# A change to a kernel

A Trainium2 kernel in raw Bass. Each change is traced through the code before it is run; then its result is given, and at the end why.

## The inputs

From the reference program:

~~~python
D_MODEL = 1024
BATCH = 1
SEQ = 256
DEPTH = 1
HEAD_DIM = 64
BLK = 128
NEG_INF = -1e30
SWA_WINDOW = 128
A_Q_HEADS = 4
A_KV_HEADS = 2
A_GROUP = A_Q_HEADS // A_KV_HEADS
A_COLS = (A_Q_HEADS + 2 * A_KV_HEADS) * HEAD_DIM
DILATED_PAIRS = ((128, 1), (512, 4), (2048, 16))
B_N_GROUPS = len(DILATED_PAIRS)
B_HEADS_PER_GROUP = 4
B_HEADS = B_N_GROUPS * B_HEADS_PER_GROUP
B_COLS = 3 * B_HEADS * HEAD_DIM
SEQ_ALIGN = BLK * max(d for _, d in DILATED_PAIRS)
C_HEADS = 8
C_NOPE = 64
C_ROPE = 32
C_V = 64
Q_LORA = 256
KV_LORA = 128
ROPE_THETA = 10000.0
C_COLS = Q_LORA + KV_LORA + C_ROPE
N_IN = A_COLS + B_COLS + C_COLS
D_MIX = A_Q_HEADS * HEAD_DIM + B_HEADS_PER_GROUP * HEAD_DIM + C_HEADS * C_V
N_BUCKETS = 32
MAX_DISTANCE = 2048
N_BIAS_HEADS = A_Q_HEADS + B_HEADS
N_GROUPS = 4
EXPERTS_PER_GROUP = 8
N_EXPERTS = N_GROUPS * EXPERTS_PER_GROUP
TOP_K = 2
D_EXPERT = 256
ROW_BLK = 256
DEEPNORM_ALPHA = (2 * DEPTH) ** 0.25
DEEPNORM_BETA = (8 * DEPTH) ** -0.25
def setup_inputs(seed=0):
    out = dict(first_inputs(seed))
    for name, value in second_inputs(seed + 1).items():
        if name != "x":
            out[name + "_2"] = value
    return out
def setup_inputs(seed=0):
    import zlib
    import numpy as np
    out = dict(_drawn_inputs(seed))
    spreads = {}
    factors = {'sinks': 7.357,
     'rel_bias': 2.99,
     'mla_q_norm': 4.641,
     'b_route_group': 4.45,
     'gqa_q_norm_2': 8.0,
     'gqa_k_norm_2': 8.0,
     'mem_norm_2': 8.0,
     'diff_lambda_2': 2.882,
     'diff_subln_2': 8.0,
     'b_route_expert': 2.982}
    for name, (base, spread) in spreads.items():
        noise = np.random.default_rng([zlib.crc32(name.encode()), seed]).standard_normal(out[name].shape)
        drawn = base * np.exp(spread * noise) if base else spread * noise
        out[name] = __import__('jax').numpy.asarray(drawn.astype(out[name].dtype))
    for name, factor in factors.items():
        out[name] = (out[name] * factor).astype(out[name].dtype)
    return out
~~~

## The kernel

This version passes the check below. Parts that the changes do not touch are left out, as marked.

~~~python
import math
from contextlib import ExitStack
import numpy as np
import concourse.bass as bass
from concourse import mybir
F32 = mybir.dt.float32
BF16 = mybir.dt.bfloat16
F32R = mybir.dt.float32r
I32 = mybir.dt.int32
ALU = mybir.AluOpType
ACT = mybir.ActivationFunctionType
X = mybir.AxisListType.X
P = 128
T = 256
D = 1024
KC = D // P
COLS = 256
SLOT = KC * COLS
RING = 12
NEG = -1.0e30
LOW = -3.0e38
HD = 64
A_HEADS, B_HEADS, B_GROUPS, C_HEADS = 4, 4, 3, 8
DILATIONS = (1, 4, 16)
C_QK, C_NOPE, C_ROPE = 96, 64, 32
Q_LORA, KV_LORA = 256, 128
C_COLS = Q_LORA + KV_LORA + C_ROPE
A_COLS, B_COLS = 512, 2304
N_BUCKETS = 32
BIAS_HEADS = A_HEADS + B_HEADS * B_GROUPS
VALS = 3 * P - 1
GROUPS, PER_GROUP = 4, 8
EXPERTS = GROUPS * PER_GROUP
# ... lines 34 to 36 left out
AT_ONCE = 4
PLACES = P // AT_ONCE
BUNCHES = EXPERTS // AT_ONCE
# ... lines 40 to 50 left out
CONST = {}
# ... lines 52 to 55 left out
N_CONST = _at
def constants():
# ... lines 58 to 67 left out
    own = inv[p % 16][:, None]
# ... lines 69 to 77 left out
    c["cos_c"], c["sin_c"] = np.cos(ang).reshape(P, -1), np.sin(ang).reshape(P, -1)
    c["places"] = np.broadcast_to(t[None, :], (P, T))
    c["first32"] = np.broadcast_to(EXPERTS - np.arange(EXPERTS)[None, :], (P, EXPERTS))
# ... lines 81 to 87 stand in the diff
                     * f(N_BUCKETS - exact)).astype(np.int32)
    bucket = np.where(d < exact, d, np.minimum(large, N_BUCKETS - 1))
    of_bucket = (bucket[None, :] == np.arange(N_BUCKETS)[:, None]).astype(f)
    seen = np.zeros((BIAS_HEADS, VALS), bool)
    seen[:A_HEADS] = (dist >= 0) & (dist <= P - 1)
    for g, dil in enumerate(DILATIONS):
        at = A_HEADS + g * B_HEADS
# ... lines 95 to 103 left out
for _l in range(LAYERS):
    ITEMS += [f"in{_l}_{n}" for n in LOAD_ORDER2] + [f"out{_l}_{s}" for s in range(4)]
ITEM = {name: n for n, name in enumerate(ITEMS)}
HALF_SLOTS = ((1, 2, 3, 5), (6, 7, 0, 4))
DOWN_SLOTS = (8, 9, 10, 11)
# ... lines 109 to 116 stand in the diff
    return (n - FIRST_EXPERT) % RING if n < FIRST2 else (n - FIRST2) % MIXERS_RING
def all_loaded(n):
    return 16 * sum(PIECES.get(ITEMS[m], 1) for m in range(n + 1) if slot_of(m) == slot_of(n))
TAKEN_BY_DVE = ("bias", "xt2", "y1", "logit", "logitT", "rank", "swap")
# ... lines 121 to 133 stand in the diff
    for n, s in enumerate(steps):
        turns.append((fill[n * len(fill) // 12:(n + 1) * len(fill) // 12], s))
    turns[-1][0].extend([("mt", 0), ("mt", 1)])
# ... lines 137 to 140 left out
    jobs = [("y1", s, tt) for s, tt in Y_ORDER]
# ... lines 142 to 145 left out
    for l in range(LAYERS):
        jobs = [("xt2", l, tt, half) for tt in range(2) for half in range(2)]
# ... lines 148 to 154 left out
        tiles = [[6, 7], [8, 15], [16, 12], [13], [14], [17, 9], [18], [20], [19], [10], [22], [21], [23], [11], [], []]
        before, behind = ([[] for _ in range(len(steps) + 2)] for _ in range(2))
        before[0].append(("swap", l, 5))
        for n, own in enumerate(tiles):
# ... lines 159 to 172 left out
JOBS = [job for jobs, _ in TURNS for job in jobs]
JOB = {job: n for n, job in enumerate(JOBS)}
BY_DVE = [job[0] in TAKEN_BY_DVE for job in JOBS]
def taken(n):
    return sum(BY_DVE[m] == BY_DVE[n] for m in range(n + 1))
# ... lines 178 to 188 left out
def item_of(job):
    kind = job[0]
    if kind == "cnat":
        return ["c_q", "c_kv"]
    if kind == "tile1":
# ... lines 194 to 199 left out
    if kind in ("mk", "mv"):
# ... lines 201 to 203 left out
    if kind == "y2":
        return [f"out{job[1]}_{job[2]}"]
    return []
LAST_JOB = {}
for _n, _job in enumerate(JOBS):
# ... lines 209 to 214 stand in the diff
    _what = _job if _job[0] in OF_TILES else _job[:-1] if _job[0] in OF_ITEMS else None
    if _what and _what not in SPLITS:
        SPLITS.append(_what)
SPLIT = {what: n for n, what in enumerate(SPLITS)}
# ... lines 219 to 221 left out
def users(split):
    what = SPLITS[split]
    return [JOB[what]] if what[0] in OF_TILES else [JOB[what + (tt,)] for tt in range(2)]
def freed_by(split):
    before = [UNIT_OWNER[u - UNITS] for u, owner in enumerate(UNIT_OWNER) if owner == split and u >= UNITS]
# ... lines 227 to 230 left out
OPENING = [SPLIT[("tile1", 0)]] + [SPLIT[("tile2", l, 0)] for l in range(LAYERS)]
# ... lines 232 to 251 left out
MIX_PARTS = [[(4, 8), (0, 3), (3, 4)]] + [[(0, 6), (6, 8)]] * LAYERS
# ... lines 253 to 256 left out
def build(nc, ins, out):
    ctx = ExitStack()
    with ctx:
        def sb(name, shape, dt=F32):
            return ctx.enter_context(nc.sbuf_tensor(name, shape, dt))
        def sem(name):
            return ctx.enter_context(nc.semaphore(name))
# ... lines 264 to 273 left out
        const = sb("const", [P, N_CONST])
        x_nat = sb("x_nat", [P, 2 * D])
        tiles = sb("tiles", [P, TILES2 * T])
        v_nat = sb("v_nat", [P, 2048])
        q_c = sb("q_c", [P, C_HEADS * T])
        k_c = sb("k_c", [P, C_HEADS * T])
        v_c = sb("v_c", [P, 1024])
        bias = sb("bias", [P, BIAS_HEADS * T])
# ... lines 282 to 286 left out
        causal_b = sb("causal_b", [P, P], BF16)
# ... lines 288 to 290 left out
        router = router_w[:, :].rearrange("p (k n) -> p k n", k=KC)
        flags = sb("flags", [P, 2 * (ROUNDS - 1) * BUNCHES + 2], I32)
        psum = ctx.enter_context(nc.psum_tensor("psum", [P, 8, 512], F32))
        def bank(n):
            return psum[:, n, :]
        def c_(name):
            a, b = CONST[name]
            return const[:, a:b]
        ident, swap, headsum, before = c_("ident"), c_("swap"), c_("headsum"), c_("before")
        slots = ring[:, :].rearrange("p (s k n) -> p s k n", s=RING, k=KC)
        x2 = x_nat[:, :].rearrange("p (t d) -> p t d", t=2)
# ... lines 302 to 307 stand in the diff
            wide = P if SPLITS[n][0] in OF_TILES else COLS
            a = units_before(n) % UNITS * KC * P
# ... lines 310 to 316 stand in the diff
        qc3 = q_c[:, :].rearrange("p (h t) -> p h t", h=C_HEADS)
        kc3 = k_c[:, :].rearrange("p (h t) -> p h t", h=C_HEADS)
        vc3 = v_c[:, :].rearrange("p (t n) -> p t n", t=2)
        bias3 = bias[:, :].rearrange("p (h t) -> p h t", h=BIAS_HEADS)
# ... lines 321 to 324 left out
        post_row = bias[:, 0:2048].rearrange("p (n d) -> p n d", n=2)
        vec_rows = q_c[:, 1024:1024 + P]
        c_nat = mixT[:, 0:2 * C_COLS].rearrange("p (t n) -> p t n", t=2)
        c_qT = mixT[:, 832:832 + 512].rearrange("p (k t) -> p k t", k=2)
        c_kvT = mixT[:, 1344:1600]
        rope_t = mixT[:, 1600:2048]
        qc_nat = probs[:, 0:1536].rearrange("p (t n) -> p t n", t=2)
        w_uq = tiles[:, 10 * T:10 * T + 1536].rearrange("p (k n) -> p k n", k=2)
        w_ukv = tiles[:, 5 * T:5 * T + 1024]
        mem_nat = tiles[:, 4096:6144].rearrange("p (t d) -> p t d", t=2)
        mem4 = tiles[:, 4096:6144].rearrange("p (t k q) -> p t k q", t=2, k=KC)
        memT = [a[:, :].rearrange("p (k t) -> p k t", k=KC) for a in (xT, k_c)]
        mem_k = v_c[:, :].rearrange("p (l n t) -> p l n t", l=LAYERS, n=2)
        mem_v = v_nat[:, 1024:2048].rearrange("p (l t n) -> p l t n", l=LAYERS, t=2)
        places4 = tiles[:, 0:256].rearrange("p (t e s) -> p t e s", t=2, e=AT_ONCE)
        places2 = tiles[:, 0:256].rearrange("p (t s) -> p t s", t=2)
# ... lines 341 to 360 left out
        sink = col(A_HEADS)
        route_b = col(1)
# ... lines 363 to 369 left out
        lam_p = v_nat[:, 1024:1280]
# ... lines 371 to 374 left out
        unseen_sb, bias_sb = probsT[0:BIAS_HEADS, 512:512 + VALS], probsT[0:BIAS_HEADS, 1024:1024 + VALS]
# ... lines 376 to 396 left out
        cnt_b, more_f, scan = rcol(BUNCHES), rcol(56), rcol(56)
        any_more = rcol(1)
        ones = rcol(P)
# ... lines 400 to 408 stand in the diff
        p_act, p_dve = sem("p_act"), sem("p_dve")
        setup = sem("setup")
        c_sums, c_rstd, c_scaled = sem("c_sums"), sem("c_rstd"), sem("c_scaled")
        qc_roped, kc_roped = sem("qc_roped"), sem("kc_roped")
        scores, maxed, exped = sem("scores"), sem("maxed"), sem("exped")
        normed, turned, turned_out = sem("normed"), sem("turned"), sem("turned_out")
        o_ready, o_out = sem("o_ready"), sem("o_out")
        mem_sum, mem_scaled = sem("mem_sum"), sem("mem_scaled")
        ln_var, ln_rstd, ln_done = sem("ln_var"), sem("ln_rstd"), sem("ln_done")
        route_dif, route_exp, route_m, route_x = sem("route_dif"), sem("route_exp"), sem("route_m"), sem("route_x")
        chosen_done, routed = sem("chosen_done"), sem("routed")
        placed, gathered_ready, gathered_out = sem("placed"), sem("gathered_ready"), sem("gathered_out")
        back_ready, back_out = sem("back_ready"), sem("back_out")
        gu_half = sem("gu_half")
        gu_ready, gate_exped, hidden_done = sem("gu_ready"), sem("gate_exped"), sem("hidden_done")
        hT_ready, hT_out = sem("hT_ready"), sem("hT_out")
        y_ready, y0_out, y1_out, summed = sem("y_ready"), sem("y0_out"), sem("y1_out"), sem("summed")
        more_in, more_down_in, more_used = sem("more_in"), sem("more_down_in"), sem("more_used")
        moe_done = sem("moe_done")
        x_scaled = sem("x_scaled")
        y_sum, y_rstd, x_done = sem("y_sum"), sem("y_rstd"), sem("x_done")
        lam_sum, lam_exp = sem("lam_sum"), sem("lam_exp")
        sigmoid = sem("sigmoid")
        roped, squared, gate_silu, gated = sem("roped"), sem("squared"), sem("gate_silu"), sem("gated")
        o_squared, sub_done, k_copied = sem("o_squared"), sem("sub_done"), sem("k_copied")
        router_in, latent_in = sem("router_in"), sem("latent_in")
        highs, lows = sem("highs"), sem("lows")
        x_highs, x_lows, mix_highs, mix_lows = sem("x_highs"), sem("x_lows"), sem("mix_highs"), sem("mix_lows")
        act_chain, dve_chain, moe_chain = sem("act_chain"), sem("dve_chain"), sem("moe_chain")
        stored = sem("stored")
# ... lines 439 to 449 left out
        def _(sp):
            def source(name):
                w_in, w_out = ins["w_in"][0], ins["w_out"][0]
                def k_rows(w, a, b):
                    return w[:, a:b].rearrange("(k p) n -> p k n", p=P)
                if name == "c_q":
# ... lines 456 to 461 stand in the diff
                    at = A_COLS + 768 * "qkv".index(name[2]) + 256 * int(name[3])
                    return k_rows(w_in, at, at + 256)
                if name[:5] == "w_out":
                    s = int(name[5])
                    return k_rows(w_out, 256 * s, 256 * s + 256)
                if name[:4] == "mem_":
                    at = 256 * "kv".index(name[4])
                    return k_rows(ins["w_mem_kv_2"][int(name[5])], at, at + 256)
                if name[:2] == "in":
                    l, n = int(name[2]), int(name[4:])
                    return k_rows(ins["w_in_2"][l], 256 * n, 256 * n + 256)
                l, s = int(name[3]), int(name[5])
# ... lines 474 to 487 stand in the diff
                else:
                    sp.wait_ge(p_ready, LAST_JOB[ITEMS[n]] + 1)
            def load_bunch(b, first):
                for k in FIRST_BUNCH if first else HALF_SLOTS[0] + HALF_SLOTS[1] + DOWN_SLOTS:
# ... lines 492 to 500 left out
                    elif k == MIXERS_RING:
                        sp.wait_ge(p_ready, JOB[("y1", 3, 1)] + 1)
                    if k in DOWN_SLOTS:
                        w = ins["w_expert_down"][0, bass.ds(b * AT_ONCE + DOWN_SLOTS.index(k), 1)]
                        sp.dma_start(ring[:, k * SLOT:(k + 1) * SLOT],
                                     w.rearrange("o (p k) n -> p (o k n)", p=P)).then_inc(loaded[k], 16)
                    else:
                        half = int(k in HALF_SLOTS[1])
                        rows = slice(4 * half, 4 * half + 4)
                        for m, name in enumerate(("w_expert_gate", "w_expert_up")):
                            w = ins[name][0, bass.ds(b * AT_ONCE + HALF_SLOTS[half].index(k), 1)]
# ... lines 512 to 560 stand in the diff
            sp.wait_ge(routed, 1)
            some = sp.value_load(flags[0:1, 112:113], min_val=0, max_val=1)
            with sp.If(some):
                with sp.Fori(0, ROUNDS - 1) as r:
                    with sp.Fori(0, BUNCHES) as g:
                        flag = sp.value_load(flags[0:1, bass.ds(r * BUNCHES + g, 1)], min_val=0, max_val=1)
                        with sp.If(flag):
                            n = sp.value_load(flags[0:1, bass.ds(r * BUNCHES + g + 56, 1)], min_val=0, max_val=55)
                            sp.wait_ge(y_ready, n * 2 + 2 * BUNCHES)
# ... lines 570 to 580 left out
            for n in range(FIRST2, len(ITEMS)):
                if n == FIRST2:
                    sp.wait_ge(gu_ready, BUNCHES)
# ... lines 584 to 587 left out
            for tt in range(2):
                sp.wait_ge(x_done, 2 * LAYERS - 1 + tt)
                sp.dma_start(out2[:, tt, :], x2[:, tt, :]).then_inc(stored, 16)
# ... lines 591 to 596 stand in the diff
            pool.wait_ge(ln_done, 2)
            for n, name in enumerate(("ln2_g", "ln2_b")):
                pool.dma_start(ln_row[:, n, :], ins[name][0].partition_broadcast(P)).then_inc(ln2_in, 16)
# ... lines 600 to 603 left out
        def _(pe):
            def arrived(name):
                pe.wait_ge(loaded[slot_of(ITEM[name])], all_loaded(ITEM[name]))
# ... lines 607 to 610 left out
            def turned_product(dst, job, phase):
                pe.wait_ge(lows, SPLIT[job] + 1)
                w = split_of(SPLIT[job])
                for k in range(KC):
                    if k in (0, 4) and SPLIT[job] == OPENING[phase]:
                        pe.wait_ge(x_lows, x_part(phase, len(X_PARTS[phase]) - 2 + k // 4))
# ... lines 617 to 619 left out
            def natural_product(dst, job, low, order, waits):
                pe.wait_ge(lows, SPLIT[job[:-1]] + 1)
                w = split_of(SPLIT[job[:-1]])
                own = slice(P * job[-1], P * job[-1] + P)
# ... lines 624 to 637 left out
            def slot(name):
                return slots[:, slot_of(ITEM[name])]
            def natural(dst, src, tt, w, a, b):
                for k in range(KC):
                    mm = pe.matmul(dst, src[:, k, P * tt:P * tt + P], w[:, k, a:b], start=(k == 0), stop=(k == KC - 1))
                return mm
# ... lines 644 to 648 left out
            def run(job, j):
                kind = job[0]
                dst = bank(6 + j % 2)
                if j >= 2:
                    if BY_DVE[j - 2]:
                        pe.wait_ge(p_dve, taken(j - 2))
                    else:
                        pe.wait_ge(p_act, taken(j - 2))
# ... lines 657 to 659 left out
                if kind == "vec":
                    pe.wait_ge(const_in, 16)
                    pe.wait_ge(vec_in, 16 * 10)
                    mm = pe.transpose(dst[:, 0:41], vec_rows[0:41, :], ident[0:41, 0:41])
                elif kind == "xt":
                    pe.wait_ge(x_in, 16)
                    pe.wait_ge(const_in, 16)
# ... lines 667 to 679 stand in the diff
                    from_act(("tile1", 3))
                    for tt in range(2):
                        mm = pe.transpose(dst[:, P * tt:P * tt + P], tile3[:, 3, P * tt:P * tt + P], ident)
# ... lines 683 to 801 left out
                        from_act(("tile1", tile))
# ... lines 803 to 819 left out
                        from_act(("tile1", 10 + 2 * g + 1))
# ... lines 821 to 863 left out
            def run_turn(step):
                kind, l, h = STEPS[step]
                pe.wait_ge(normed, step + 1)
                pr = probs[:, 1152 * (step % 2):1152 * (step % 2) + 1152]
                for m in range(T_JOBS[kind]):
# ... lines 869 to 872 left out
                    if kind in "AC":
                        at = [0, P, 2 * P]
                    elif kind == "B":
                        at = [P * m, 3 * P + T * m, 3 * P + T * m + P]
                    else:
                        at = [0, T, P, T + P]
# ... lines 879 to 920 left out
            def bunch(i, more, n):
# ... lines 922 to 1049 left out
        def _(act):
            chain = [0]
            def link(ins_):
                chain[0] += 1
                ins_.then_inc(act_chain, 1)
                act.wait_ge(act_chain, chain[0])
            act.preload_act_table_set("natural_log_exp_and_others")
            act.dma_start(bucket_sb[:, 0:VALS], ins["const_bucket"]).then_inc(table_in, 16)
            act.dma_start(rel_sb, ins["rel_bias"]).then_inc(table_in, 16)
            act.dma_start(unseen_sb, ins["const_unseen"]).then_inc(table_in, 16)
            def take(job, j):
                kind = job[0]
                src = bank(6 + j % 2)
                act.wait_ge(p_ready, j + 1)
                if kind == "vec":
# ... lines 1065 to 1071 stand in the diff
                    n = job[1]
                    q = n < 2 or 4 <= n < 10
                    op = act.activation(tile3[:, n, :], src[:, 0:T], ACT.Copy, scale=(HD ** -0.5 if q else 1.0))
# ... lines 1075 to 1101 left out
                elif kind == "mt":
                    k = job[1]
                    for l in range(LAYERS):
                        for c in range(2):
                            at = 16 + 8 * l + 2 * k + c
# ... lines 1107 to 1114 left out
                elif kind == "tile2":
                    l, n = job[1:]
                    if 12 <= n <= 15:
                        act.activation(sq_tile(n), src[:, 0:T], ACT.Square).then_inc(squared, 1)
                        at = (37 if n < 15 else 39) + l
# ... lines 1120 to 1144 left out
            def exps(step):
                kind, l, h = STEPS[step]
                act.wait_ge(maxed, step + 1)
                pr = probs[:, 1152 * (step % 2):1152 * (step % 2) + 1152]
# ... lines 1149 to 1152 left out
                b0 = s_first(step)
# ... lines 1154 to 1175 left out
                else:
                    s = bank(b0 % 3)
                    for tt in range(2):
                        op = act.activation(pr[:, T * tt:T * tt + T], s[:, T * tt:T * tt + T], ACT.Exp,
                                            bias=n_[:, tt:tt + 1], scale=HD ** -0.5, accum_out=s_[:, tt:tt + 1])
# ... lines 1181 to 1202 left out
            def layer_stats(n, tt):
                act.wait_ge(ln_var, 2 * n + tt + 1)
                inverse_root(ln_rs[:, tt:tt + 1], mv3[:, tt, 1:2], bias=eps5).then_inc(ln_rstd, 1)
# ... lines 1206 to 1214 left out
            def high(n):
                item = item_split(n)
# ... lines 1217 to 1230 stand in the diff
                    if phase:
                        act.wait_ge(gated, D_HEADS // 2 * phase)
                act.wait_ge(o_out, STEP[MIX_LAST[phase][part]] + 1)
                own = slice(*MIX_PARTS[phase][part])
                act.activation(a_high3[:, own, :], mix3[:, own, :], ACT.Copy).then_inc(mix_highs, 1)
# ... lines 1236 to 1241 left out
            def bunch(i):
# ... lines 1243 to 1248 left out
                act.activation(gate_e, bank(6)[:, 0:DE], ACT.Exp, scale=-1.0).then_inc(gate_exped, 1)
# ... lines 1250 to 1296 left out
                    if job == ("tile1", 0):
# ... lines 1298 to 1348 left out
        def _(dve):
            chain = [0]
            def link(ins_):
                chain[0] += 1
                ins_.then_inc(dve_chain, 1)
                dve.wait_ge(dve_chain, chain[0])
# ... lines 1355 to 1364 left out
            dve.memset(bucket_sb[:, VALS:VALS + 1], 0.0)
            dve.memset(zeros_b[:, :], 0.0).then_inc(setup, 1)
            dve.wait_ge(const_in, 16)
# ... lines 1368 to 1374 stand in the diff
                return dve.tensor_scalar(dst, dst, 1.0 / n, eps, ALU.mult, ALU.add)
            def lambda_sums():
                dve.wait_ge(small_in, 64)
# ... lines 1378 to 1383 left out
            def latent_sums():
                dve.wait_ge(p_act, taken(JOB[("cnat", 1)]))
# ... lines 1386 to 1419 left out
            def take(job, j):
# ... lines 1421 to 1448 left out
                elif kind == "swap":
# ... lines 1450 to 1460 left out
                    op.then_inc(p_dve, 1)
                    dve.wait_ge(p_dve, taken(j))
# ... lines 1463 to 1467 left out
            def exchange(l):
                dve.wait_ge(roped, rope_nth(l, 15))
                dve.wait_ge(p_act, taken(JOB[("vn", l, 16)]))
                link(dve.tensor_copy(tile3[0:HD, 16, :], tile3[HD:P, 15, :]))
                dve.tensor_copy(tile3[HD:P, 16, :], tile3[0:HD, 15, :]).then_inc(k_copied, 1)
            def maxes(step):
                kind, l, h = STEPS[step]
                par = step % 2
                m_, n_ = mx[:, 8 * par:8 * par + 8], nm[:, 4 * par:4 * par + 4]
                pr = probs[:, 1152 * par:1152 * par + 1152]
                b0 = s_first(step)
                if kind in "AB" and step >= 2:
                    dve.wait_ge(turned, t_first(step - 1))
                def biased(dst, s, b, m):
                    return dve.tensor_tensor_reduce(out=dst, in0=s, in1=b, scale=1.0, scalar=LOW, op0=ALU.add,
                                                    op1=ALU.max, accum_out=m)
# ... lines 1484 to 1491 stand in the diff
                    heads = A_HEADS + h
# ... lines 1493 to 1505 stand in the diff
                elif kind == "C":
                    dve.wait_ge(scores, b0 + 1)
                    s = bank(b0 % 3)
                    dve.tensor_reduce(m_[:, 0:1], s[:, 0:P], X, ALU.max)
                    link(dve.tensor_reduce(m_[:, 1:2], s[:, P:3 * P], X, ALU.max))
                    dve.tensor_scalar(n_[:, 0:2], m_[:, 0:2], -(C_QK ** -0.5), None, ALU.mult).then_inc(maxed, 1)
                elif kind == "D":
                    for tt in range(2):
                        dve.wait_ge(scores, b0 + tt + 1)
# ... lines 1515 to 1517 left out
                    dve.tensor_scalar(n_[:, 0:4], m_[:, 0:4], -(32 ** -0.5), None, ALU.mult).then_inc(maxed, 1)
                else:
                    dve.wait_ge(scores, b0 + 1)
                    link(dve.tensor_reduce(m_[:, 0:2], bank(b0 % 3).rearrange("p (m t) -> p m t", m=2), X, ALU.max))
                    dve.tensor_scalar(n_[:, 0:2], m_[:, 0:2], -(HD ** -0.5), None, ALU.mult).then_inc(maxed, 1)
            def norms(step):
# ... lines 1524 to 1526 left out
                pr = probs[:, 1152 * par:1152 * par + 1152]
# ... lines 1528 to 1644 left out
            def bunch(i, g, r):
# ... lines 1646 to 1651 left out
                else:
# ... lines 1653 to 1655 left out
                    else:
                        at = CONST["places"][0] + PLACES
# ... lines 1658 to 1701 left out
            def x_half(tt, half):
                return x2[:, tt, 512 * half:512 * half + 512]
            def summed_half(tt, half):
# ... lines 1705 to 1717 stand in the diff
                dve.tensor_tensor(mix_low3[:, own, :], mix3[:, own, :], as_f32(a_high3[:, own, :]), ALU.subtract
                                  ).then_inc(mix_lows, 1)
            def silu(l, n):
# ... lines 1721 to 1725 left out
            def sub_norm(l, n):
                dve.wait_ge(p_act, taken(JOB[("hso", l, n)]))
# ... lines 1728 to 1736 left out
            def gained(l, m, tt):
                if (m, tt) == (0, 0):
                    dve.wait_ge(post_in, 32)
                dve.wait_ge(p_act, taken(JOB[("y2", l, m, tt)]))
                own = slice(COLS * m, COLS * m + COLS)
                return dve.tensor_tensor(y_nat[:, tt, own], y_nat[:, tt, own], post_row[:, l, own], ALU.mult)
            def end_layer(l, tt):
                dve.wait_ge(p_act, taken(JOB[("y2", l, 3, tt)]))
# ... lines 1745 to 1751 left out
            for jobs, what in TURNS:
                if what in STEP:
                    step = STEP[what]
                    if step == 0:
                        dve.wait_ge(bias_in, 16)
                    if not opens(step):
                        norms(step - 1)
                    maxes(step)
                    if not opens(step) and not opens(step - 1) and STEPS[step - 2][0] != "D":
                        outs(step - 2)
# ... lines 1762 to 1770 left out
                    if what == ("B", 0, 3):
                        mix_low_part(0, 0)
                    if what[0] == "D" and what[2] == 4:
# ... lines 1774 to 1782 stand in the diff
                        lows_due = []
                    lows_due = lows_due + SPLIT_AT.get(j, [])
                    if job == ("tile1", 0):
                        latent_sums()
                    if job == ("tile1", 2):
# ... lines 1788 to 1801 left out
                    if job[:2] == ("y1", 3):
                        dve.wait_ge(p_dve, taken(j))
# ... lines 1804 to 1862 left out
~~~

## The check

Each version is built for the chip and then run in the instruction-level simulator with its race detector on. The run must end, and the outputs must be finite and agree with the reference within bounds. A version can fail by a data race, a semaphore race, a deadlock, NaN or inf, wrong values, a read of memory that it has not written, or a refusal by the build. The simulator fills memory that was never written with NaN and refuses most reads of bytes that still belong to an earlier tile.

## Change 1, to the kernel above

~~~diff
--- before.py
+++ after.py
@@ -81,7 +81,7 @@
     c["round_from"] = np.broadcast_to(
         np.repeat(PLACES * np.arange(1, ROUNDS), BUNCHES)[None, :], (P, (ROUNDS - 1) * BUNCHES))
     table = np.concatenate([np.asarray(c[n], f).reshape(P, -1) for n, _ in _WIDTHS], axis=1)
-    dist = 2 * P - 1 - np.arange(VALS)
+    dist = np.arange(VALS) + 1 - P
     d = np.maximum(dist, 0)
     exact = N_BUCKETS // 2
     large = exact + (np.log(np.maximum(d, 1).astype(f) / f(exact)) / f(math.log(2048 / exact))
@@ -109,8 +109,7 @@
 FIRST_BUNCH = (1, 2, 3, 5, 6, 7, 0, 8, 9, 4, 10, 11)
 FIRST2 = FIRST_EXPERT + RING * BUNCHES
 MIXERS_RING = 5
-PIECES = {"a_q": A_HEADS}
-PIECES.update({f"bunch{b}_{k}": 2 for b in range(BUNCHES) for half in HALF_SLOTS for k in half})
+PIECES = {f"bunch{b}_{k}": 2 for b in range(BUNCHES) for half in HALF_SLOTS for k in half}
 def slot_of(n):
     if n < FIRST_EXPERT:
         return n % MIXERS_RING
@@ -121,13 +120,14 @@
 Y_ORDER = ((0, 0), (0, 1), (1, 0), (1, 1), (2, 0), (3, 0), (2, 1), (3, 1))
 def schedule():
     turns = []
-    jobs = [("xt", k) for k in range(4)] + [("cnat", 0), ("bias",), ("cnat", 1), ("vec",)]
+    jobs = [("xt", k) for k in range(4)] + [("bias",), ("cnat", 0), ("cnat", 1), ("vec",)]
     jobs += [("tile1", n) for n in range(4)]
-    jobs += [("ct",), ("ckt",), ("avn",), ("cq", 0, 0), ("cq", 0, 1), ("cq", 1, 0), ("cq", 1, 1)]
-    jobs += [("ck", k) for k in range(4)] + [("cv", 0), ("cv", 1)] + [("cqt", k) for k in range(4)]
+    jobs += [("ct",), ("tile1", 4), ("ckt",), ("avn",), ("cq", 0, 0), ("cq", 0, 1), ("cq", 1, 0), ("cq", 1, 1)]
+    jobs += [("tile1", 5)] + [("ck", k) for k in range(4)] + [("cv", 0), ("cv", 1)]
+    jobs += [("tile1", 10)] + [("cqt", k) for k in range(4)] + [("tile1", 11)]
     turns.append((jobs, None))
-    fill = []
-    for g in range(B_GROUPS):
+    fill = [("bv", 0, 0), ("bv", 0, 1)]
+    for g in range(1, B_GROUPS):
         fill += [("tile1", 4 + 2 * g), ("tile1", 5 + 2 * g), ("tile1", 10 + 2 * g), ("tile1", 11 + 2 * g),
                  ("bv", g, 0), ("bv", g, 1)]
     steps = [("A", 0, h) for h in range(A_HEADS)] + [("C", 0, h) for h in range(C_HEADS)]
@@ -209,6 +209,7 @@
     for _name in item_of(_job):
         LAST_JOB[_name] = _n
 UNITS = 6
+A_Q_TILES = (("tile1", 0), ("tile1", 1))
 OF_TILES, OF_ITEMS = ("tile1", "tile2"), ("bv", "y1", "y2")
 SPLITS = []
 for _job in JOBS:
@@ -302,6 +303,7 @@
         x4 = x_nat[:, :].rearrange("p (t k q) -> p t k q", t=2, k=KC)
         xT3 = xT[:, :].rearrange("p (k t) -> p k t", k=KC)
         y_nat = tiles[:, 0:2048].rearrange("p (t d) -> p t d", t=2)
+        xT_1 = k_c[:, :].rearrange("p (k t) -> p k t", k=KC)
         mix3 = mixT[:, :].rearrange("p (k t) -> p k t", k=KC)
         a_high3, x_low3, mix_low3 = (a[:, :].rearrange("p (k t) -> p k t", k=KC) for a in (a_high, x_low, mix_low))
         def split_of(n):
@@ -310,7 +312,11 @@
             return [w[:, a:a + KC * wide].rearrange("p (k n) -> p k n", k=KC) for w in (w_high, w_low)]
         def raw_of(n):
             what, s = SPLITS[n], slots[:, slot_of(item_split(n))]
+            if what in A_Q_TILES:
+                return s.rearrange("p k (g m d) -> p k m g d", g=2, m=2)[:, :, what[1]]
             return s[:, :, P * (what[-1] % 2):P * (what[-1] % 2) + P] if what[0] in OF_TILES else s
+        def split_like_raw(n):
+            return [w.rearrange("p k (g d) -> p k g d", g=2) if SPLITS[n] in A_Q_TILES else w for w in split_of(n)]
         def as_f32(a):
             return a.bitcast(F32)
         tile3 = tiles[:, :].rearrange("p (n t) -> p n t", n=TILES2)
@@ -400,9 +406,10 @@
         rank3 = rank.rearrange("p (t e) -> p t e", t=2)
         gates3 = gates.rearrange("p (t e) -> p t e", t=2)
         chosen3 = chosen.rearrange("p (t e) -> p t e", t=2)
-        bias_dram = nc.dram_tensor("bias_rows", [BIAS_HEADS, P, VALS], F32, kind="Internal").ap()
+        bias_dram = nc.dram_tensor("bias_rows", [BIAS_HEADS, VALS], F32, kind="Internal").ap()
         loaded = [sem(f"loaded{s}") for s in range(RING)]
         x_in, const_in, vec_in, small_in = sem("x_in"), sem("const_in"), sem("vec_in"), sem("small_in")
+        const_rest_in = sem("const_rest_in")
         ln1_in, ln2_in, post_in = sem("ln1_in"), sem("ln2_in"), sem("post_in")
         table_in, bias_out, bias_in, mem_in = sem("table_in"), sem("bias_out"), sem("bias_in"), sem("mem_in")
         p_ready = sem("p_ready")
@@ -456,6 +463,8 @@
                     return k_rows(w_in, A_COLS + B_COLS, A_COLS + B_COLS + Q_LORA)
                 if name == "c_kv":
                     return k_rows(w_in, A_COLS + B_COLS + Q_LORA, A_COLS + B_COLS + C_COLS)
+                if name == "a_q":
+                    return k_rows(w_in, 0, 256)
                 if name == "a_kv":
                     return k_rows(w_in, 256, 512)
                 if name[:2] == "b_":
@@ -474,14 +483,8 @@
                 return k_rows(ins["w_out_2"][l], 256 * s, 256 * s + 256)
             def load(n):
                 name, s = ITEMS[n], slot_of(n)
-                if name == "a_q":
-                    for m, h in enumerate((0, 2, 1, 3)):
-                        sp.dma_start(slots[:, s, :, HD * m:HD * m + HD],
-                                     ins["w_in"][0, :, HD * h:HD * h + HD].rearrange("(k p) n -> p k n", p=P)
-                                     ).then_inc(loaded[s], 16)
-                else:
-                    src = source(name)
-                    sp.dma_start(slots[:, s, :, 0:src.shape[2]], src).then_inc(loaded[s], 16)
+                src = source(name)
+                sp.dma_start(slots[:, s, :, 0:src.shape[2]], src).then_inc(loaded[s], 16)
             def used_up(n):
                 if n in LAST_SPLIT:
                     sp.wait_ge(lows, LAST_SPLIT[n] + 1)
@@ -512,49 +515,24 @@
                             sp.dma_start(slots[:, k, 4 * m:4 * m + 4, :],
                                          w.rearrange("o (p k) n -> p (o k) n", p=P)[:, rows, :]
                                          ).then_inc(loaded[k], 16)
-            def small_loads():
-                def vec(at, n, src):
-                    sp.dma_start(vec_rows[at:at + n, 0:src.shape[1]], src).then_inc(vec_in, 16)
-                vec(0, 16, ins["pre_norm_2"].rearrange("l (k q) -> (l k) q", q=P))
-                vec(16, 16, ins["mem_norm_2"].rearrange("l (k q) -> (l k) q", q=P))
-                vec(32, 2, ins["mla_q_norm"].rearrange("l (k q) -> (l k) q", q=P))
-                vec(34, 1, ins["mla_kv_norm"])
-                for at, name in ((35, "diff_subln_2"), (37, "gqa_q_norm_2"), (39, "gqa_k_norm_2")):
-                    for j in range(2):
-                        sp.dma_start(vec_rows[at:at + 2, HD * j:HD * j + HD], ins[name]).then_inc(vec_in, 16)
-                sp.dma_start(sink, ins["sinks"][0].partition_broadcast(P)).then_inc(small_in, 16)
-                sp.dma_start(route_b[0:GROUPS, :], ins["b_route_group"].rearrange("o g -> g o")).then_inc(small_in, 16)
-                sp.dma_start(route_b[GROUPS:GROUPS + EXPERTS, :],
-                               ins["b_route_expert"].rearrange("o g e -> (g e) o")).then_inc(small_in, 16)
-                sp.dma_start(lam_p, ins["diff_lambda_2"].rearrange("l a d -> (l a d)").partition_broadcast(P)
-                               ).then_inc(small_in, 16)
+            sp.dma_start(ident, ins["const_table"][:, 0:P]).then_inc(const_in, 16)
             sp.dma_start(x2, ins["x"][0].rearrange("(t p) d -> p t d", p=P)).then_inc(x_in, 16)
-            sp.dma_start(const[:, :], ins["const_table"]).then_inc(const_in, 16)
             for n in range(FIRST_EXPERT):
                 if n >= MIXERS_RING:
                     used_up(n - MIXERS_RING)
                 load(n)
                 if n == 2:
-                    small_loads()
+                    sp.dma_start(const[:, P:N_CONST], ins["const_table"][:, P:N_CONST]).then_inc(const_rest_in, 16)
+                    sp.wait_ge(p_dve, taken(JOB[("bias",)]))
+                    sp.dma_start(bias_dram, bias_sb).then_inc(bias_out, 16)
+                if n == 3:
                     sp.dma_start(w_uq, ins["w_uq"][0].rearrange("(k p) n -> p k n", p=P)).then_inc(latent_in, 16)
                     sp.dma_start(w_ukv, ins["w_ukv"][0]).then_inc(latent_in, 16)
                 if n == 4:
                     sp.dma_start(mem_nat, ins["mem_2"][0].rearrange("(t p) d -> p t d", p=P)).then_inc(mem_in, 16)
-                if n == MIXERS_RING:
-                    sp.wait_ge(p_dve, taken(JOB[("bias",)]))
-                    sp.dma_start(bias_dram, bias_sb.unsqueeze(1).to_broadcast([BIAS_HEADS, P, VALS])
-                                 ).then_inc(bias_out, 16)
                     sp.wait_ge(bias_out, 16)
-                    shifted = bass.AP(tensor=bias_dram.tensor, offset=P - 1,
-                                      ap=[[VALS - 1, P], [P * VALS, BIAS_HEADS], [1, T]])
+                    shifted = bass.AP(tensor=bias_dram.tensor, offset=0, ap=[[1, P], [VALS, BIAS_HEADS], [1, T]])
                     sp.dma_start(bias3, shifted).then_inc(bias_in, 16)
-                if n == MIXERS_RING + 1:
-                    sp.dma_start(router[:, :, 0:GROUPS],
-                                 ins["w_route_group"][0].rearrange("(k p) n -> p k n", p=P)).then_inc(router_in, 16)
-                    for g in range(GROUPS):
-                        sp.dma_start(router[:, :, GROUPS + PER_GROUP * g:GROUPS + PER_GROUP * (g + 1)],
-                                     ins["w_route_expert"][0, g].rearrange("(k p) n -> p k n", p=P)
-                                     ).then_inc(router_in, 16)
             load_bunch(0, True)
             with sp.Fori(1, BUNCHES) as b:
                 load_bunch(b, False)
@@ -591,6 +569,28 @@
             sp.wait_ge(stored, 32)
         @block.gpsimd
         def _(pool):
+            def small_loads():
+                def vec(at, n, src):
+                    pool.dma_start(vec_rows[at:at + n, 0:src.shape[1]], src).then_inc(vec_in, 16)
+                vec(0, 16, ins["pre_norm_2"].rearrange("l (k q) -> (l k) q", q=P))
+                vec(16, 16, ins["mem_norm_2"].rearrange("l (k q) -> (l k) q", q=P))
+                vec(32, 2, ins["mla_q_norm"].rearrange("l (k q) -> (l k) q", q=P))
+                vec(34, 1, ins["mla_kv_norm"])
+                for at, name in ((35, "diff_subln_2"), (37, "gqa_q_norm_2"), (39, "gqa_k_norm_2")):
+                    for j in range(2):
+                        pool.dma_start(vec_rows[at:at + 2, HD * j:HD * j + HD], ins[name]).then_inc(vec_in, 16)
+                pool.dma_start(sink, ins["sinks"][0].partition_broadcast(P)).then_inc(small_in, 16)
+                pool.dma_start(route_b[0:GROUPS, :], ins["b_route_group"].rearrange("o g -> g o")).then_inc(small_in, 16)
+                pool.dma_start(route_b[GROUPS:GROUPS + EXPERTS, :],
+                               ins["b_route_expert"].rearrange("o g e -> (g e) o")).then_inc(small_in, 16)
+                pool.dma_start(lam_p, ins["diff_lambda_2"].rearrange("l a d -> (l a d)").partition_broadcast(P)
+                               ).then_inc(small_in, 16)
+            small_loads()
+            pool.dma_start(router[:, :, 0:GROUPS],
+                           ins["w_route_group"][0].rearrange("(k p) n -> p k n", p=P)).then_inc(router_in, 16)
+            for g in range(GROUPS):
+                pool.dma_start(router[:, :, GROUPS + PER_GROUP * g:GROUPS + PER_GROUP * (g + 1)],
+                               ins["w_route_expert"][0, g].rearrange("(k p) n -> p k n", p=P)).then_inc(router_in, 16)
             pool.wait_ge(p_ready, JOB[("mt", 3)] + 1)
             for n, name in enumerate(("ln1_g", "ln1_b")):
                 pool.dma_start(ln_row[:, n, :], ins[name][0].partition_broadcast(P)).then_inc(ln1_in, 16)
@@ -667,13 +667,13 @@
                     mm = turn4(dst, x4, job[1])
                 elif kind == "bias":
                     pe.wait_ge(table_in, 48)
-                    pe.wait_ge(setup, 2)
+                    pe.wait_ge(setup, 1)
                     mm = pe.matmul(dst[0:BIAS_HEADS, 0:VALS + 1], rel_sb, bucket_sb, start=True, stop=True)
                 elif kind == "cnat":
                     from_act(("xt", 3))
                     tt = job[1]
-                    natural(dst[:, 0:Q_LORA], xT3, tt, slot("c_q"), 0, 256)
-                    mm = natural(dst[:, Q_LORA:C_COLS], xT3, tt, slot("c_kv"), 0, C_COLS - Q_LORA)
+                    natural(dst[:, 0:Q_LORA], xT_1, tt, slot("c_q"), 0, 256)
+                    mm = natural(dst[:, Q_LORA:C_COLS], xT_1, tt, slot("c_kv"), 0, C_COLS - Q_LORA)
                 elif kind == "tile1":
                     mm = turned_product(dst, job, 0)
                 elif kind == "avn":
@@ -1065,7 +1065,8 @@
                     op = act.activation(vecs[:, :], src[:, 0:41], ACT.Copy)
                 elif kind in ("xt", "x1t"):
                     k = job[1]
-                    op = act.activation(xT3[:, 2 * k:2 * k + 2, :], src.rearrange("p (c t) -> p c t", c=2), ACT.Copy)
+                    to = xT_1 if kind == "xt" else xT3
+                    op = act.activation(to[:, 2 * k:2 * k + 2, :], src.rearrange("p (c t) -> p c t", c=2), ACT.Copy)
                 elif kind == "cnat":
                     op = act.activation(c_nat[:, job[1], :], src[:, 0:C_COLS], ACT.Copy)
                 elif kind == "tile1":
@@ -1217,14 +1218,14 @@
                 act.wait_ge(loaded[slot_of(item)], all_loaded(item))
                 if freed_by(n) >= 0:
                     act.wait_ge(p_ready, freed_by(n) + 1)
-                act.activation(split_of(n)[0], raw_of(n), ACT.Copy).then_inc(highs, 1)
+                act.activation(split_like_raw(n)[0], raw_of(n), ACT.Copy).then_inc(highs, 1)
             def x_high(phase, part):
                 if phase == 0:
                     act.wait_ge(p_act, taken(JOB[("xt", 3)]))
                 else:
                     act.wait_ge(p_dve, taken(JOB[("xt2", phase - 1, part // 2, part % 2)]))
                 own = X_PARTS[phase][part]
-                act.activation(a_high3[own], xT3[own], ACT.Copy).then_inc(x_highs, 1)
+                act.activation(a_high3[own], (xT3 if phase else xT_1)[own], ACT.Copy).then_inc(x_highs, 1)
             def mix_high(phase, part):
                 if part == 0:
                     act.wait_ge(p_ready, max(users(SPLIT[("y1", 0) if phase == 0 else ("y2", phase - 1, 0)] - 1)) + 1)
@@ -1368,7 +1369,6 @@
             for tt in range(2):
                 dve.tensor_scalar(diagonal[:, P * tt:P * tt + P], ident, ALPHA, None, ALU.mult)
             dve.tensor_copy(ident_b[:, :], ident)
-            dve.tensor_copy(causal_b[:, :], c_("causal")).then_inc(setup, 1)
             def rms(dst, src, n, junk, eps):
                 link(dve.tensor_tensor_reduce(out=junk, in0=src, in1=src, scale=1.0, scalar=0.0,
                                               op0=ALU.mult, op1=ALU.add, accum_out=dst))
@@ -1484,8 +1484,8 @@
                 if kind == "A":
                     dve.wait_ge(scores, b0 + 1)
                     s = bank(b0 % 3)
-                    biased(pr[:, 0:P], s[:, 0:P], bias3[:, h, P:T], m_[:, 0:1])
-                    link(biased(pr[:, P:3 * P], s[:, P:3 * P], bias3[:, h, :], m_[:, 1:2]))
+                    biased(pr[:, 0:P], s[:, 0:P], bias3[:, h, P - 1::-1], m_[:, 0:1])
+                    link(biased(pr[:, P:3 * P], s[:, P:3 * P], bias3[:, h, ::-1], m_[:, 1:2]))
                     dve.tensor_scalar(n_[:, 0:2], m_[:, 0:2], sink[:, h:h + 1], -1.0, ALU.max, ALU.mult
                                       ).then_inc(maxed, 1)
                 elif kind == "B":
@@ -1493,13 +1493,13 @@
                     dve.wait_ge(scores, b0 + 1)
                     biased(pr[:, 0:384].rearrange("p (g t) -> p g t", g=3),
                            bank(b0 % 3)[:, 0:384].rearrange("p (g t) -> p g t", g=3),
-                           bias3[:, heads:BIAS_HEADS:B_HEADS, P:T], m_[:, 0:1])
+                           bias3[:, heads:BIAS_HEADS:B_HEADS, P - 1::-1], m_[:, 0:1])
                     dve.wait_ge(scores, b0 + 2)
                     biased(pr[:, 384:896].rearrange("p (g t) -> p g t", g=2),
                            bank((b0 + 1) % 3).rearrange("p (g t) -> p g t", g=2),
-                           bias3[:, heads:heads + B_HEADS + 1:B_HEADS, :], m_[:, 1:2])
+                           bias3[:, heads:heads + B_HEADS + 1:B_HEADS, ::-1], m_[:, 1:2])
                     dve.wait_ge(scores, b0 + 3)
-                    link(biased(pr[:, 896:1152], bank((b0 + 2) % 3)[:, 0:T], bias3[:, heads + 2 * B_HEADS, :],
+                    link(biased(pr[:, 896:1152], bank((b0 + 2) % 3)[:, 0:T], bias3[:, heads + 2 * B_HEADS, ::-1],
                                 m_[:, 2:3]))
                     link(dve.tensor_tensor(m_[:, 1:2], m_[:, 1:2], m_[:, 2:3], ALU.max))
                     dve.tensor_scalar(n_[:, 0:2], m_[:, 0:2], -1.0, None, ALU.mult).then_inc(maxed, 1)
@@ -1705,13 +1705,13 @@
                 return bank(2 * tt + half)
             def low(n):
                 dve.wait_ge(highs, n + 1)
-                dve.tensor_tensor(split_of(n)[1], raw_of(n), as_f32(split_of(n)[0]), ALU.subtract).then_inc(lows, 1)
+                w_h, w_l = split_like_raw(n)
+                dve.tensor_tensor(w_l, raw_of(n), as_f32(w_h), ALU.subtract).then_inc(lows, 1)
             def x_low_part(phase, part):
                 dve.wait_ge(x_highs, x_part(phase, part))
-                if phase == 0:
-                    dve.wait_ge(p_ready, JOB[("cnat", 1)] + 1)
                 own = X_PARTS[phase][part]
-                dve.tensor_tensor(x_low3[own], xT3[own], as_f32(a_high3[own]), ALU.subtract).then_inc(x_lows, 1)
+                dve.tensor_tensor(x_low3[own], (xT3 if phase else xT_1)[own], as_f32(a_high3[own]), ALU.subtract
+                                  ).then_inc(x_lows, 1)
             def mix_low_part(phase, part):
                 dve.wait_ge(mix_highs, mix_part(phase, part))
                 own = slice(*MIX_PARTS[phase][part])
@@ -1774,9 +1774,11 @@
                         exchange(what[1])
                     drained = 0
                 for job in jobs:
-                    if job == ("vec",):
+                    if job == ("cnat", 0):
                         for half in range(2):
                             x_low_part(0, half)
+                        dve.wait_ge(const_rest_in, 16)
+                        dve.tensor_copy(causal_b[:, :], c_("causal")).then_inc(setup, 1)
                     if what is None:
                         for n in lows_due:
                             low(n)
~~~

### Trace

1. The diff, hunk by hunk.
   - `dist` is reversed in sign and origin.
   - `PIECES` loses `a_q`. `a_q` now comes in one DMA, and the head reorder moves into `raw_of` and `split_like_raw`.
   - `schedule()` swaps `bias` before `cnat` and moves `tile1` 4, 5, 10 and 11 from the fill into the opening turn. `bv` group 0 stays in the fill.
   - `xT_1`, a view of `k_c`, replaces xT for `xt`, `cnat`, `x_high` and `x_low_part` of phase 0.
   - `bias_dram` becomes [BIAS_HEADS, VALS], and its readers are reversed with `::-1`.
   - `const` is loaded in two DMAs, on `const_in` and the new `const_rest_in`.
   - The small loads and router loads move from sp to pool.
   - The `latent_in` and bias DMAs move to other load trips.
   - PE waits `setup` 1 instead of 2. The `causal_b` copy moves to the DVE's `("cnat", 0)`.
   - `x_low_part` loses its wait on `cnat` 1.

2. Bias values. The AP `[[1, P], [VALS, BIAS_HEADS], [1, T]]` gives `bias3[p,h,m] = row[p+m]`, with top index 127+255 = 382 in 383 values. Reversed over 256, column c reads row[p+255-c], whose `dist` is p+255-c+1-128 = p+128-c. Over `P - 1::-1` it reads row[p+127-c], so dist is p-c. At p=0, c=0 the distances are 128 and 0. The old indexing was `shifted` = row[127-p+c], with dist 255-127+p-c = p+128-c over all T, and p-c from column P. Both agree. The partition comes from dim 0 of an SBUF operand and the step of -1 lies along the free dimension.

3. Head order of `a_q`. The old DMA order was (0, 2, 1, 3), so tile 0 held heads 0 and 2 and tile 1 held 1 and 3. `(g m d)` with m fixed picks heads m and 2+m, in the same 64-column order. The split shape `(g d)` with g=2 and d=64 makes 128. The semaphore count falls from 64 to 16, and `all_loaded` counts 1 by `PIECES.get(..., 1)`. These match.

4. Does sp deadlock at its wait for `bias`? Before it come `ident`, x, loads 0 to 2 and the const rest, so PE's `xt` and `bias` have their inputs: `table_in` from act and `setup` 1 from the first DVE memsets. The rest of const is issued before the wait, so the DVE's `const_rest_in` wait is met. `SPLIT_AT` and `ITEMS` are not printed, so whether a `low` needing item 3 stands ahead of `bias` on the DVE cannot be read. No printed line makes a cycle.

5. `setup`: both increments are the DVE's. Value 1 is the memset of `zeros_b`, which follows the memset of `bucket_sb`, and of these `bias` needs just the memset of `bucket_sb`. `causal_b` is written before later `lows` increments that PE waits on ahead of any score, and the DVE queue is strict FIFO. The const columns past P reach the other engines by the same chain, as far as printed lines go.

6. `xT_1` in `k_c`. The writer is the `xt` take on ACT. The readers are `cnat` on PE (after `from_act(("xt", 3))`), `x_high` on ACT after `taken(JOB[("xt", 3)])`, and `x_low_part` after `x_highs`. The next writers of `k_c` come with the `ckt` and `ck` jobs. Could they meet the DVE read? `tile1` 0 is the opening of phase 0 and waits `x_lows` for both halves, and it precedes `ckt` and `ck` on PE, so any take behind `p_ready` of `ckt` or `ck` follows the last read. The dropped wait on `cnat` 1 protected xT from a writer while `cnat` read it; `cnat` no longer reads xT. The definition of `x_low` is left out, but it would not put this wait back in need.

7. Pool loads. `vec` sends 4 plus 6 DMAs, which is 10, and PE waits 16*10. `small_in` gets 4, and the DVE waits 64. `vec_rows` lies in `q_c`, not in `k_c`. The memory of `router_w` is not printed.

8. Moved `tile1` jobs and their destinations. The take is `act.activation(tile3[:, n, :], ...)`, so tile n covers columns 256n to 256n+255 of `tiles`. What lives there in the opening turn?
   - `w_uq = tiles[:, 10 * T:10 * T + 1536]`: columns 2560 to 4095, tiles 10 to 15.
   - `w_ukv = tiles[:, 5 * T:5 * T + 1024]`: columns 1280 to 2303, tiles 5 to 8.
   - `mem_nat`: columns 4096 up, tiles 16 to 23.

9. Each moved tile against those. Tile 4 (1024 to 1279) touches none. Tiles 10 and 11 lie in `w_uq`, but stand after the four `cq` jobs; PE is in order and the take waits `p_ready`, so the query weights are used by then. Tile 5 is columns 1280 to 1535, the first 256 columns of `w_ukv`, for two of the eight heads (64 + 64 columns each, if head by head). Its place is after `("cq", 1, 1)` and before `("ck", 0)` to `("ck", 3)` and `("cv", 0)`, `("cv", 1)`.

10. Are the `ck` and `cv` jobs the readers of `w_ukv`? Their matmul lines are left out. The shape settles most of it: 128 latent rows by 1024 columns is 8 heads of 64 key and 64 value columns. `ck` with 4 jobs and `cv` with 2 are the only jobs making those key and value columns, and the printed lines show no other copy of the weight. Before the change no tile above 3 was written until the opening turn ended, which protected the weights.

11. Order between ACT's write of tile 5 and PE's reads. Call `tile1` 5 job j. PE's `run` for `ck` 0 (j+1) waits only for taken(j-1), the take of `cq` 1 1. ACT's take of j waits `p_ready` j+1, which PE gives as soon as `tile1` 5 is done. So ACT writes columns 1280 to 1535 while PE runs `ck` 0 on the same columns, and neither waits for the other. `ck` 1 (j+2) does wait for taken(j), so from there on, and certainly in `cv`, PE reads B's query projection where the weights were. The architecture page of the Trainium skill states that engines run in parallel and are ordered through semaphores alone, so the first meeting is unordered.

12. Could a hidden wait in `ck` order it? A wait for `tile1` 5 would make the clobber certain, giving wrong keys. A wait the other way would have to hold ACT's take until `cv` is done, while PE's `ck` 1 waits for that take; that would hang. The printed take of `tile1` shows no such wait.

13. Ranking: the overlap of tile 5 with `w_ukv` is certain. It shows first as an unordered write by ACT beside PE's read in `ck` 0, and behind that as wrong keys and values. The unprinted order of splits in step 4 is only a possibility. The forecast is a data race, with wrong values as the next likeliest report.

Verdict before the run: it fails with a data race (chance of passing: 8 in 100).

### Result

The version failed with a data race.

~~~text
RaceCondition: Single-core race (core 0)
WRITE(tiles) without proper synchronization with prior op READ(tiles) which is PE instruction #213, but this WRITE is only synchronized with PE instructions through #212.
Prior Instruction I-689 :  PE Matmult wait:S[latent_in]>=32 out=[dt.float32@psum_set+3584:[[4096, 64], [1, 256]]] in=[dt.float32@mixT_set+1344:[[2048, 128], [1, 256]], dt.float32@tiles_set+1280:[[6144, 128], [1, 64]]] start_tensor_calc=True stop_tensor_calc=True tile_size=(128, 64) tile_position=(0, 0) 
Current Instruction I-4721 : ACT Activation wait:S[p_ready]>=21 out=[dt.float32@tiles_set+1280:[[6144, 128], [1, 256]]] in=[dt.float32@psum_set+3072:[[4096, 128], [1, 256]], 0, 0.125, 0] func=ActivationFunctionType.Copy  update:S[p_act]++1
~~~

## Trying a fix

Step 11 found it. `p_ready` >= 21 is the take of `("tile1", 5)`, ACT's write of 256 columns at `tiles` 1280; PE instruction #213 is `("ck", 0)` reading `w_ukv` there after `latent_in` >= 32. The projection must follow every `w_ukv` reader, `ck` and `cv`.

~~~diff
--- before.py
+++ after.py
@@ -124,5 +124,5 @@
     jobs += [("tile1", n) for n in range(4)]
     jobs += [("ct",), ("tile1", 4), ("ckt",), ("avn",), ("cq", 0, 0), ("cq", 0, 1), ("cq", 1, 0), ("cq", 1, 1)]
-    jobs += [("tile1", 5)] + [("ck", k) for k in range(4)] + [("cv", 0), ("cv", 1)]
+    jobs += [("ck", k) for k in range(4)] + [("cv", 0), ("cv", 1), ("tile1", 5)]
     jobs += [("tile1", 10)] + [("cqt", k) for k in range(4)] + [("tile1", 11)]
     turns.append((jobs, None))
~~~

ACT's write of tile 5 now waits for a `p_ready` count that PE reaches only after `cv` 1, so all reads of `w_ukv` precede it. Splits keep the order 4, 5, 10, 11, and tiles 10 and 11 still follow `cq`. The left-out `SPLIT_AT` may place conversions badly around the later job, and the first race may have hidden a fault in the moved loads or in `k_c`. These risks look smaller than the cure. Chance of passing: 77 in 100.

The patched version passed the check.

The pass confirms that the race is gone and that the later job brings no deadlock in the simulator; the patched version was not run on a chip. The patch cures the fault and gives up only the projection's place ahead of `ck` and `cv`. "must follow every `w_ukv` reader" is stricter than needed: only the reads of the 256 shared columns must come first. That `cv` reads the weight rests on left-out lines. The `ck` matmul lines are left out too, but the message supports naming #213 `("ck", 0)`: it writes bank 7, which is `6 + j % 2` for job 21, and reads `c_kvT` and the first columns of `w_ukv`.

## Why change 1 failed

The deciding rule, from the Trainium skill's architecture page, is that engines run in parallel and only semaphores order them. The starting kernel kept `("tile1", 5)` in the fill, behind `cv` on PE, so its take waited for a `p_ready` count past the weight's reads. A chip would be harmed too (not run): PE can read projected queries as weights.

The trace in hindsight. The forecast was right. Steps 9 to 11 decided it: the overlap and the missing wait.

Step 11, "waits only for taken(j-1)": I-689 also waits `latent_in` 32, though that does not order ACT's take. Step 11, "from there on, and certainly in `cv`": not settled. Under step 9's head-by-head layout, `ck` 1 would read columns past the overwritten 256; with all keys stored first, `cv` would escape instead. The lines deciding this are left out.

Steps 4, 5, 6 and 10 lean on left-out lines. The message bears out step 10 for one read of the weight. The patched version's pass settles, in the simulator, the deadlock doubt of step 4 and the dropped wait of step 6, and it agrees with step 9 on tiles 10 and 11, which still lie in `w_uq`.

To carry over. When a job is moved earlier in a schedule, compare the columns its take writes with every view of the same buffer, and check that every read of the shared columns that needs the old contents is ordered before that write.
